# A change to a kernel

A Trainium2 kernel in Tile. Each change is traced through the code before it is run; then its result is given, and at the end why.

## The inputs

From the reference program:

~~~python
D_MODEL = 1024
BATCH = 1
SEQ = 512
DEPTH = 2
DEC_BATCH = 1
DEC_SEQ = 512
PAST_LEN = 128
ATT_HEADS = 8
ATT_KV_HEADS = 2
ATT_GROUP = ATT_HEADS // ATT_KV_HEADS
ATT_HEAD_DIM = 64
WINDOW = 128
ATT_BLOCK = 128
ROPE_THETA = 500000.0
ROPE_DIM = ATT_HEAD_DIM // 4
HG_HEADS = 8
HG_KEY_DIM = 64
HG_VAL_DIM = 64
HG_CHUNK = 64
D_FF = 4 * D_MODEL
ALPHA = (2 * DEPTH) ** 0.25
BETA = (8 * DEPTH) ** -0.25
LN_EPS = 1e-5
RMS_EPS = 1e-6
ATT_Q = ATT_HEADS * ATT_HEAD_DIM
ATT_KV = ATT_KV_HEADS * ATT_HEAD_DIM
HG_K = HG_HEADS * HG_KEY_DIM
HG_V = HG_HEADS * HG_VAL_DIM
SPLIT_SIZES = (ATT_Q, ATT_KV, ATT_KV, HG_K, HG_K, HG_K, HG_V, HG_V, D_MODEL, D_MODEL)
D_IN = sum(SPLIT_SIZES)
kernel_name = 'hybrid_gated_swa_hgrn2_encoder'
_drawn_inputs = setup_inputs
def setup_inputs(seed: int = 0) -> dict:
    key = jax.random.key(seed)
    ks = jax.random.split(key, 16)
    n = jax.random.normal
    f32 = jnp.float32
    return {
        'x_prompt': n(ks[0], (BATCH, SEQ, D_MODEL), f32),
        'x_sample': n(ks[1], (DEC_BATCH, DEC_SEQ, D_MODEL), f32),
        'w_in': n(ks[2], (DEPTH, D_MODEL, D_IN), f32) * D_MODEL ** -0.5,
        'att_sink': n(ks[3], (DEPTH, ATT_HEADS), f32) * 0.5,
        'hgrn_lb': n(ks[4], (DEPTH, 2, HG_K), f32) * 0.5,
        'hgrn_norm_g': 1.0 + 0.02 * n(ks[5], (DEPTH, HG_VAL_DIM), f32),
        'w_proj_att': n(ks[6], (DEPTH, ATT_Q, D_MODEL), f32) * ATT_Q ** -0.5,
        'w_proj_hgrn': n(ks[7], (DEPTH, HG_V, D_MODEL), f32) * HG_V ** -0.5,
        'w_out': n(ks[8], (DEPTH, D_MODEL, D_MODEL), f32) * (D_MODEL ** -0.5 * BETA),
        'ln1_g': 1.0 + 0.02 * n(ks[9], (DEPTH, D_MODEL), f32),
        'ln1_b': 0.02 * n(ks[10], (DEPTH, D_MODEL), f32),
        'w_ff1': n(ks[11], (DEPTH, D_MODEL, D_FF), f32) * D_MODEL ** -0.5,
        'w_ff2': n(ks[12], (DEPTH, D_FF, D_MODEL), f32) * (D_FF ** -0.5 * BETA),
        'ln2_g': 1.0 + 0.02 * n(ks[13], (DEPTH, D_MODEL), f32),
        'ln2_b': 0.02 * n(ks[14], (DEPTH, D_MODEL), f32),
    }
def setup_inputs(seed=0):
    import zlib
    import numpy as np
    out = dict(_drawn_inputs(seed))
    spreads = {}
    factors = {'att_sink': 8.0, 'hgrn_lb': 6.963, 'hgrn_norm_g': 8.0}
    for name, (base, spread) in spreads.items():
        noise = np.random.default_rng([zlib.crc32(name.encode()), seed]).standard_normal(out[name].shape)
        drawn = base * np.exp(spread * noise) if base else spread * noise
        out[name] = __import__('jax').numpy.asarray(drawn.astype(out[name].dtype))
    for name, factor in factors.items():
        out[name] = (out[name] * factor).astype(out[name].dtype)
    return out
~~~

## The kernel

This version passes the check below.

~~~python
from contextlib import ExitStack
import numpy as np
import concourse.bass as bass
import concourse.tile as tile
from concourse import mybir
from concourse._compat import with_exitstack
F32 = mybir.dt.float32
F32R = mybir.dt.float32r
U8 = mybir.dt.uint8
AF = mybir.ActivationFunctionType
ALU = mybir.AluOpType
AX = mybir.AxisListType
PSUM = bass.MemoryType.PSUM
DEPTH = 2
D = 1024
SEQ = 512
NG = 2
P = 128
KT = D // P
DFF = 4 * D
ALPHA = (2 * DEPTH) ** 0.25
LN_EPS = 1e-5
RMS_EPS = 1e-6
NEG = -1.0e30
ROPE_THETA = 500000.0
ROPE_DIM = 16
C_AQ, C_AK, C_AV = 0, 512, 640
C_HQ, C_FF, C_FB, C_HI, C_HG = 768, 1280, 1792, 2304, 2816
C_GA, C_GB = 3328, 4352
K_COS, K_SIN, K_MASK, K_ID, K_ONE, K_END = 0, 512, 1024, 1408, 1536, 1664
LEVELS = (1, 2, 4, 8, 16, 32, 64)
SHORT = LEVELS[:5]
CHUNKS = ((0, 1, 2), (3, 2, 1))
M_END = (1 + len(SHORT)) * 32
def shape_constants():
    half = ROPE_DIM // 2
    inv = np.power(
        np.float32(ROPE_THETA),
        -np.arange(0, ROPE_DIM, 2, dtype=np.float32) / np.float32(ROPE_DIM),
    ).astype(np.float32)
    ang = np.arange(SEQ, dtype=np.float32)[None, :] * inv[:, None]
    c = np.zeros((P, K_END), np.float32)
    m = np.zeros((P, M_END), np.float32)
    c[:, K_COS:K_COS + SEQ] = 1.0
    for r in range(P):
        d = r % 64
        if d < ROPE_DIM:
            c[r, K_COS:K_COS + SEQ] = np.cos(ang[d % half])
            c[r, K_SIN:K_SIN + SEQ] = np.sin(ang[d % half]) * (-1.0 if d < half else 1.0)
    q = np.arange(P)[:, None]
    j = np.arange(P)[None, :]
    c[:, K_MASK:K_MASK + P] = np.where(j >= q, 0.0, NEG)
    c[:, K_MASK + 2 * P:K_MASK + 3 * P] = np.where(j <= q, 0.0, NEG)
    c[:, K_ID:K_ID + P] = np.eye(P, dtype=np.float32)
    c[:, K_ONE:K_ONE + P] = np.where(q // 64 == j // 64, 1.0 / 64.0, 0.0)
    s = np.arange(P)[:, None]
    r = s % 32
    i = np.arange(32)[None, :]
    m[:, :32] = r == i
    for n, h in enumerate(SHORT):
        m[:, (n + 1) * 32:(n + 2) * 32] = (r // (2 * h) == i // (2 * h)) & (r // h != i // h)
    return c, m
@with_exitstack
def tile_encoder_trunk(
    ctx: ExitStack,
    tc: tile.TileContext,
    x_prompt, x_sample, w_in, att_sink, hgrn_lb, hgrn_norm_g, w_proj_att, w_proj_hgrn,
    w_out, ln1_g, ln1_b, w_ff1, w_ff2, ln2_g, ln2_b, cst, msk,
    y_prompt, y_sample,
):
    nc = tc.nc
    glob = ctx.enter_context(tc.tile_pool(name="glob", bufs=1))
    psum = ctx.enter_context(tc.tile_pool(name="psum", bufs=4, space=PSUM))
    dram = ctx.enter_context(tc.tile_pool(name="dram", bufs=1, space=bass.MemoryType.DRAM))
    xin = [x_prompt[0], x_sample[0]]
    yout = [y_prompt[0], y_sample[0]]
    x_res = dram.tile([NG * SEQ, D], F32, name="x_res")
    o_sp = [dram.tile([8, P, NG * SEQ], F32, name=f"o_sp{l}") for l in range(DEPTH)]
    gates = [dram.tile([2, KT, P, NG * SEQ], F32, name=f"gates{l}") for l in range(DEPTH)]
    def mm_ps():
        return psum.tile([P, 512], F32, tag="mm", name="mm")
    def sm_ps():
        return psum.tile([P, 512], F32, tag="sm", name="sm")
    def raw_tile():
        return glob.tile([P, 1024], F32, tag="raw", name="raw", bufs=3)
    def w_tile():
        return glob.tile([P, 2, 1024], F32R, tag="w", name="w", bufs=3)
    def slots(pool):
        return lambda: pool.tile([P, 2048], F32R, tag="X", name="X", bufs=8)
    ident = glob.tile([P, P], F32, name="ident")
    nc.scalar.dma_start(ident, cst[:, K_ID:K_ID + P])
    def split(hi, lo, src, eng=None, first=None):
        (first or nc.scalar.copy)(hi, src)
        (eng or nc.gpsimd).tensor_tensor(lo, src, hi.bitcast(F32), op=ALU.subtract)
    def pool_copy(dst, src):
        nc.gpsimd.tensor_scalar(dst, src, 1.0, None, op0=ALU.mult)
    def load_w(srcs, first=None, second=None):
        raw = raw_tile()
        rv = raw.rearrange("p (k n) -> p k n", n=P)
        k = 0
        for s in srcs:
            n = s.shape[0] // P
            nc.sync.dma_start(rv[:, k:k + n, :], s.rearrange("(k p) n -> p k n", p=P))
            k += n
        w = w_tile()
        split(w[:, 0, :k * P], w[:, 1, :k * P], raw[:, :k * P], second, first)
        return w.rearrange("p a (k n) -> p a k n", n=P)
    def mm3(ps, steps):
        n = len(steps)
        for i, (ah, al, bh, bl) in enumerate(steps):
            nc.tensor.matmul(ps, ah, bh, start=(i == 0), stop=False)
            nc.tensor.matmul(ps, ah, bl, start=False, stop=False)
            nc.tensor.matmul(ps, al, bh, start=False, stop=(i == n - 1))
    class Fm:
        def __init__(self, alloc):
            self.t = {
                (g, q, a): alloc().rearrange("p (k t) -> p k t", t=SEQ)
                for g in range(NG) for q in range(2) for a in range(2)
            }
        def at(self, g, k, a):
            return self.t[g, k // 4, a][:, k % 4, :]
        def put(self, j, nat):
            g, t0 = divmod(j * P, SEQ)
            for q in range(2):
                ps = sm_ps()
                for k in range(4):
                    nc.tensor.transpose(
                        ps[:, k * P:(k + 1) * P], nat[:, (4 * q + k) * P:(4 * q + k + 1) * P], ident
                    )
                pv = ps.rearrange("p (k t) -> p k t", t=P)
                hi = self.t[g, q, 0][:, :, t0:t0 + P]
                nc.scalar.copy(hi, pv)
                nc.vector.tensor_tensor(
                    self.t[g, q, 1][:, :, t0:t0 + P], pv, hi.bitcast(F32), op=ALU.subtract
                )
    def project(w, x, g, ks=range(KT)):
        ps = mm_ps()
        mm3(ps, [(w[:, 0, i], w[:, 1, i], x.at(g, k, 0), x.at(g, k, 1)) for i, k in enumerate(ks)])
        return ps
    def layer_norm(y, gb, st):
        s6 = st.tile([P, 2, nc.vector.BN_STATS_DIM], F32, tag="s6", name="s6", bufs=2)
        for n in range(2):
            nc.vector.bn_stats(s6[:, n], y[:, n * 512:(n + 1) * 512])
        mv = st.tile([P, nc.vector.BN_AGGR_DIM], F32, tag="mv", name="mv", bufs=2)
        nc.vector.bn_aggr(mv, s6)
        rs = st.tile([P, 1], F32, tag="rs", name="rs", bufs=2)
        nc.scalar.activation(out=rs, in_=mv[:, 1:2], func=AF.Sqrt, bias=LN_EPS)
        nc.vector.reciprocal(rs, rs)
        nb = st.tile([P, 1], F32, tag="nb", name="nb", bufs=2)
        nc.vector.tensor_scalar(nb, mv[:, 0:1], rs, -1.0, op0=ALU.mult, op1=ALU.mult)
        a, b = y[:, :512], y[:, 512:]
        nc.scalar.activation(out=b, in_=b, func=AF.Identity, bias=nb, scale=rs)
        nc.vector.scalar_tensor_tensor(a, a, mv[:, 0:1], gb[0][0], op0=ALU.subtract, op1=ALU.mult)
        nc.vector.tensor_tensor(b, b, gb[0][1], op=ALU.mult)
        nc.vector.scalar_tensor_tensor(a, a, rs, gb[1][0], op0=ALU.mult, op1=ALU.add)
        nc.gpsimd.tensor_tensor(b, b, gb[1][1], op=ALU.add)
    def gate_maker(l, x, pool):
        todo = [(w, m) for w in range(2) for m in range(KT)]
        def gate(n=1):
            for _ in range(n):
                if not todo:
                    return
                which, m = todo.pop(0)
                c0 = (C_GA, C_GB)[which] + m * P
                w = load_w([w_in[l][:, c0:c0 + P]])
                for g in range(NG):
                    gt = pool.tile([P, SEQ], F32, tag="gt", name="gt", bufs=2)
                    nc.scalar.activation(out=gt, in_=project(w, x, g), func=AF.Sigmoid)
                    nc.sync.dma_start(gates[l][which, m][:, g * SEQ:(g + 1) * SEQ], gt)
                    yield
        return gate
    def hgrn(l, x, gate):
        with tc.tile_pool(name=f"hg{l}", bufs=1) as hp:
            mk = hp.tile([P, M_END], U8, name="mk")
            mk_raw = raw_tile()
            nc.sync.dma_start(mk_raw[:, :M_END], msk)
            nc.vector.tensor_copy(mk, mk_raw[:, :M_END])
            ones = hp.tile([P, P], F32R, name="ones")
            nc.sync.dma_start(mk_raw[:, P * 2:P * 3], cst[:, K_ONE:K_ONE + P])
            nc.vector.tensor_copy(ones, mk_raw[:, P * 2:P * 3])
            bd = [hp.tile([P, 2, SEQ], F32, name=f"bd{g}") for g in range(NG)]
            near = [hp.tile([P, 4, 2, 32], F32, name=f"near{g}") for g in range(NG)]
            at = [hp.tile([P, 4, 2, P], F32, name=f"at{g}") for g in range(NG)]
            st = [hp.tile([P, 2, 3, P], F32, name=f"st{g}") for g in range(NG)]
            for t in bd + near + at + st:
                nc.gpsimd.memset(t, 0.0)
            def t2k(dt=F32):
                return hp.tile([P, SEQ], dt, tag="t2k", name="t2k", bufs=5)
            def prep(p, u):
                for col in (C_FF, C_FB, C_HQ, C_HI, C_HG):
                    if l == 0 and p == 0 and col == C_FF:
                        w = w_first
                    else:
                        w = load_w(
                            [w_in[l][:, col + p * P:col + (p + 1) * P]],
                            *((nc.vector.tensor_copy, nc.vector) if l == 0 and p == 0 and col in (C_FB,) else ()),
                        )
                    for g in range(NG):
                        ps = project(w, x, g)
                        r = u[g]
                        if col in (C_FF, C_FB):
                            d = int(col == C_FB)
                            if not d:
                                r["f"] = hp.tile([P, 2, SEQ], F32, tag="F", name="F", bufs=3)
                                r["k"] = hp.tile([P, 2, SEQ], F32, tag="K", name="K", bufs=4)
                            f = r["f"][:, 1 - d]
                            nc.scalar.activation(out=f, in_=ps, func=AF.Sigmoid)
                            if l:
                                nc.gpsimd.tensor_scalar(
                                    f, f, oml[:, d, p:p + 1], lb[:, d, p:p + 1], op0=ALU.mult, op1=ALU.add
                                )
                            nc.gpsimd.tensor_scalar(r["k"][:, d], f, -1.0, 1.0, op0=ALU.mult, op1=ALU.add)
                        elif col == C_HQ:
                            sg = t2k()
                            nc.scalar.activation(out=sg, in_=ps, func=AF.Sigmoid)
                            q = t2k()
                            nc.vector.scalar_tensor_tensor(
                                q, ps, 0.125, sg, op0=ALU.mult, op1=ALU.mult
                            )
                            r["q"] = hp.tile([P, 2, SEQ], F32, tag="Q", name="Q", bufs=4)
                            nc.vector.tensor_tensor(
                                r["q"], q.unsqueeze(1).to_broadcast([P, 2, SEQ]), r["f"], op=ALU.mult
                            )
                            r["q0"] = q
                        elif col == C_HI:
                            vt = t2k()
                            nc.scalar.copy(vt, ps)
                            ps = sm_ps()
                            for c in range(4):
                                s = slice(c * P, (c + 1) * P)
                                nc.tensor.transpose(ps[:, s], vt[:, s], ident)
                            v = hp.tile([P, 4, P], F32, tag="V", name="V", bufs=2)
                            nc.scalar.copy(v, ps)
                            r["v"] = v
                        else:
                            sg = t2k()
                            nc.scalar.activation(out=sg, in_=ps, func=AF.Sigmoid)
                            hg = hp.tile([P, SEQ], F32, tag="hg", name="hg", bufs=2)
                            nc.vector.tensor_tensor(hg, ps, sg, op=ALU.mult)
                            r["hg"] = hg
                        yield
            def keys(r, h):
                return bass.AP(
                    r["k"].tensor, r["k"].offset, [list(r["k"].ap[0]), [2 * h, SEQ // (2 * h)], [SEQ + h, 2], [1, h]]
                )
            def queries(r, h):
                return bass.AP(
                    r["q"].tensor, r["q"].offset, [list(r["q"].ap[0]), [2 * h, SEQ // (2 * h)], [SEQ + h, 2], [1, h]]
                )
            def spread(g, src):
                for e in range(2):
                    hs = slice(64 * e, 64 * e + 64)
                    dst = bd[g][hs, e, :]
                    if len(src.shape) == 4:
                        dst = dst.rearrange("p (n x h) -> p n x h", x=2, h=src.shape[3])
                    if e:
                        nc.vector.tensor_copy(dst, src[hs])
                    else:
                        nc.scalar.copy(dst, src[hs])
            def quads(g, lhs, swap):
                ps = sm_ps()
                for c in range(4):
                    for i in range(4):
                        o = c * P + 32 * (i ^ swap)
                        nc.tensor.matmul(
                            ps[32 * i:32 * i + 32, c * 64:(c + 1) * 64].rearrange("p (e t) -> p e t", e=2),
                            lhs(c, i), bd[g][:, :, o:o + 32], start=True, stop=True,
                            tile_position=(0, 32 * i),
                        )
                return ps
            def keep(g, ps, n):
                nc.vector.copy_predicated(
                    near[g].rearrange("p c e t -> p (c e) t"),
                    mk[:, n * 32:(n + 1) * 32].unsqueeze(1).to_broadcast([P, 8, 32]),
                    ps[:, :256].rearrange("p (c t) -> p c t", t=32),
                )
            def opening(g, r):
                kd = r["kd"] = hp.tile([P, SEQ], F32, tag="kx", name="kd", bufs=2)
                nc.vector.tensor_tensor(kd, r["k"][:, 0], r["k"][:, 1], op=ALU.add)
                spread(g, r["q0"])
            def diagonal(g, r):
                kd = r["kd"]
                keep(g, quads(g, lambda c, i: kd[:, c * P + 32 * i:c * P + 32 * i + 32], 0), 0)
            def short(g, r, n, h):
                spread(g, queries(r, h))
                kx = hp.tile([P, SEQ], F32, tag="kx", name="kx", bufs=2)
                nc.scalar.copy(kx.rearrange("p (n x h) -> p n x h", x=2, h=h), keys(r, h))
                ps = quads(g, lambda c, i: kx[:, c * P + 32 * i:c * P + 32 * i + 32], 0)
                keep(g, ps, n + 1)
            def middle(g, r):
                spread(g, queries(r, 32))
                ps = quads(
                    g, lambda c, i: r["k"][:, i % 2, c * P + 32 * i:c * P + 32 * i + 32], 1
                )
                A, N = at[g], near[g]
                for i in range(4):
                    hs = slice(32 * i, 32 * i + 32)
                    o = 32 * (i ^ 1)
                    eng = nc.scalar.copy if i % 2 else nc.vector.tensor_copy
                    eng(
                        A[hs, :, :, o:o + 32].rearrange("p c e t -> p (c e) t"),
                        ps[hs, :256].rearrange("p (c t) -> p c t", t=32),
                    )
                    nc.vector.tensor_copy(A[hs, :, :, hs], N[hs])
            def far(g, r):
                spread(g, queries(r, 64))
                ps = sm_ps()
                for c in range(4):
                    for d in range(2):
                        hs = slice(64 * d, 64 * d + 64)
                        o = c * P + 64 * (1 - d)
                        nc.tensor.matmul(
                            ps[hs, c * P:(c + 1) * P].rearrange("p (e t) -> p e t", e=2),
                            r["k"][:, d, c * P + 64 * d:c * P + 64 * d + 64],
                            bd[g][:, :, o:o + 64], start=True, stop=True,
                        )
                for d in range(2):
                    hs = slice(64 * d, 64 * d + 64)
                    nc.scalar.copy(
                        at[g][hs, :, :, 64 - 64 * d:128 - 64 * d].rearrange("p c e t -> p (c e) t"),
                        ps[hs].rearrange("p (c t) -> p c t", t=64),
                    )
            def grow(r, h):
                nb = SEQ // (2 * h)
                t = r["f"]
                qx = queries(r, h)
                tq = bass.AP(
                    t.tensor, t.offset + 1, [list(t.ap[0]), [2, nb], [2 * nb - 1, 2], [0, h]]
                )
                nc.vector.tensor_tensor(qx, qx, tq, op=ALU.mult)
                tv = t.rearrange("p d (n two) -> p d n two", two=2)
                for d in range(2):
                    kv = r["k"][:, d].rearrange("p (n two h) -> p n two h", two=2, h=h)[:, :, d]
                    nc.vector.tensor_tensor(
                        kv, kv, tv[:, 1 - d, :, 1 - d].unsqueeze(2).to_broadcast([P, nb, h]), op=ALU.mult
                    )
                nt = hp.tile([P, 2, nb], F32, tag=f"tot{h}", name="tot", bufs=2)
                nc.vector.tensor_tensor(nt, tv[:, :, :, 0], tv[:, :, :, 1], op=ALU.mult)
                r["f"] = nt
            def turn(g, d, r):
                ps = sm_ps()
                for i, c in enumerate(CHUNKS[d]):
                    nc.tensor.transpose(
                        ps[:, i * P:(i + 1) * P], r["k"][:, d, c * P:(c + 1) * P], ident
                    )
                kn = hp.tile([P, 3, P], F32, tag="kn", name="kn", bufs=2)
                (nc.vector.tensor_copy if d else nc.scalar.copy)(kn, ps[:, :3 * P])
                return kn
            def states(g, d, r, kn):
                S, v = st[g], r["v"]
                ps = sm_ps()
                for i, c in enumerate(CHUNKS[d]):
                    for e in range(2):
                        hs = slice(64 * e, 64 * e + 64)
                        nc.tensor.matmul(
                            ps[hs, i * 64:(i + 1) * 64], kn[:, i, hs], v[:, c, hs], start=True, stop=True
                        )
                for i, c in enumerate(CHUNKS[d]):
                    for e in range(2):
                        hs = slice(64 * e, 64 * e + 64)
                        dst = S[hs, d, i, hs]
                        src = ps[hs, i * 64:(i + 1) * 64]
                        if i == 0:
                            nc.vector.tensor_copy(dst, src)
                        else:
                            nc.vector.scalar_tensor_tensor(
                                dst, S[hs, d, i - 1, hs], r["f"][hs, 1 - d, c:c + 1], src,
                                op0=ALU.mult, op1=ALU.add,
                            )
            def finish(g, r):
                A, S, v = at[g], st[g], r["v"]
                po = sm_ps()
                for c in range(4):
                    s = slice(c * P, (c + 1) * P)
                    near_mm = [
                        (po[64 * e:64 * e + 64, s], v[:, c, 64 * e:64 * e + 64], A[:, c, e]) for e in range(2)
                    ]
                    state_mm = [
                        (po[:, s], S[:, d, i], r["q"][:, 1 - d, s])
                        for d, i in ((0, c - 1), (1, 2 - c)) if i >= 0
                    ]
                    for first, second in ((near_mm, state_mm),) if c % 2 == 0 else ((state_mm, near_mm),):
                        whole = len(first) if first is near_mm else 1
                        for i, (out, lhs, rhs) in enumerate(first):
                            nc.tensor.matmul(out, lhs, rhs, start=(i < whole), stop=False)
                        whole = len(second) if second is near_mm else 1
                        for i, (out, lhs, rhs) in enumerate(second):
                            nc.tensor.matmul(out, lhs, rhs, start=False, stop=(i >= len(second) - whole))
                sq = t2k()
                nc.scalar.activation(out=sq, in_=po, func=AF.Square)
                parts = [t2k(F32R) for _ in range(2)]
                nc.scalar.copy(parts[0], sq)
                nc.vector.tensor_tensor(parts[1], sq, parts[0].bitcast(F32), op=ALU.subtract)
                o = t2k()
                nc.vector.scalar_tensor_tensor(
                    o, po, normg[:, l:l + 1], r["hg"], op0=ALU.mult, op1=ALU.mult
                )
                r["o"], r["sq"] = o, parts
            def norm(p, u):
                rstd = []
                for r in u:
                    pm = sm_ps()
                    for a in range(2):
                        nc.tensor.matmul(pm, ones, r["sq"][a], start=(a == 0), stop=(a == 1))
                    rstd.append(t2k())
                    nc.scalar.activation(out=rstd[-1], in_=pm, func=AF.Ln, bias=RMS_EPS)
                for g, r in enumerate(u):
                    nc.scalar.activation(out=rstd[g], in_=rstd[g], func=AF.Exp, scale=-0.5)
                    nc.vector.tensor_tensor(r["o"], r["o"], rstd[g], op=ALU.mult)
                    nc.sync.dma_start(o_sp[l][4 + p][:, g * SEQ:(g + 1) * SEQ], r["o"])
            def units(p, u, prev):
                for g in range(NG):
                    opening(g, u[g])
                if prev:
                    norm(p - 1, prev)
                for g in range(NG):
                    diagonal(g, u[g])
                yield
                for n, h in enumerate(LEVELS):
                    for g in range(NG):
                        if h < 32:
                            short(g, u[g], n, h)
                        elif h == 32:
                            middle(g, u[g])
                        else:
                            far(g, u[g])
                        grow(u[g], h)
                    yield
                kn = None
                for g in range(NG):
                    for d in range(2):
                        nxt = turn(g, d, u[g])
                        if kn is not None:
                            states(*kn)
                        kn = (g, d, u[g], nxt)
                states(*kn)
                yield
                for g in range(NG):
                    finish(g, u[g])
                yield
            def blank():
                return [dict() for _ in range(NG)]
            u = blank()
            for _ in prep(0, u):
                pass
            prev = None
            for p in range(4):
                nu = blank()
                weave(units(p, u, prev), prep(p + 1, nu) if p < 3 else gate(5))
                prev, u = u, nu
            norm(3, prev)
    def weave(main, fill):
        for _ in main:
            next(fill, None)
        for _ in fill:
            pass
    def attention(l, x, gate):
        with tc.tile_pool(name=f"at{l}", bufs=1) as ap:
            tab = ap.tile([P, K_ID], F32, name="tab")
            nc.sync.dma_start(tab, cst[:, :K_ID])
            cos, sin = tab[:, K_COS:K_COS + SEQ], tab[:, K_SIN:K_SIN + SEQ]
            mask = tab[:, K_MASK:K_MASK + 3 * P]
            part = [ap.tile([P, SEQ], F32, name=f"part{i}") for i in range(2)]
            for t in part:
                nc.gpsimd.memset(t, 0.0)
            next_part = [0]
            def t2k():
                return ap.tile([P, SEQ], F32, tag="t2k", name="t2k", bufs=4)
            def rope_dup(ps, scale):
                q = t2k()
                nc.scalar.activation(out=q, in_=ps, func=AF.Copy, scale=scale)
                pr = part[next_part[0]]
                next_part[0] ^= 1
                for r in range(0, P, 64):
                    nc.sync.dma_start(pr[r:r + 8], q[r + 8:r + 16])
                    nc.sync.dma_start(pr[r + 8:r + 16], q[r:r + 8])
                t = t2k()
                nc.vector.tensor_tensor(t, pr, sin, op=ALU.mult)
                nc.vector.tensor_tensor(q, q, cos, op=ALU.mult)
                dup = []
                for e in range(2):
                    hs, os = slice(64 * e, 64 * e + 64), slice(64 - 64 * e, 128 - 64 * e)
                    z = ap.tile([P, SEQ], F32, tag="dup", name="dup", bufs=6)
                    nc.vector.tensor_tensor(z[hs], q[hs], t[hs], op=ALU.add)
                    nc.sync.dma_start(z[os], z[hs])
                    dup.append(z)
                return dup
            kst, vn, qst = {}, {}, {}
            def prep_k():
                w = load_w([w_in[l][:, C_AK:C_AK + P]])
                for g in range(NG):
                    for e, z in enumerate(rope_dup(project(w, x, g), 1.0)):
                        for a in range(2):
                            kst[g, e, a] = ap.tile([P, SEQ], F32R, name=f"kst{g}{e}{a}")
                        nc.scalar.copy(kst[g, e, 0], z)
                        nc.vector.tensor_tensor(
                            kst[g, e, 1], z, kst[g, e, 0].bitcast(F32), op=ALU.subtract
                        )
            def prep_v():
                w = load_w([w_in[l][:, C_AV:C_AV + P]])
                for g in range(NG):
                    vt = t2k()
                    nc.scalar.copy(vt, project(w, x, g))
                    ps = sm_ps()
                    for c in range(4):
                        s = slice(c * P, (c + 1) * P)
                        nc.tensor.transpose(ps[:, s], vt[:, s], ident)
                    vn[g] = ap.tile([P, 4, P], F32, name=f"vn{g}")
                    nc.scalar.copy(vn[g], ps)
            def prep_q(p):
                w = load_w([w_in[l][:, C_AQ + p * P:C_AQ + (p + 1) * P]])
                for g in range(NG):
                    qst[p, g] = []
                    for e, z in enumerate(rope_dup(project(w, x, g), 0.125)):
                        t = ap.tile([P, SEQ], F32R, tag="qs", name="qs", bufs=8)
                        nc.scalar.copy(t, z)
                        os = slice(64 - 64 * e, 128 - 64 * e)
                        nc.vector.tensor_tensor(t[os], z[os], t[os].bitcast(F32), op=ALU.subtract)
                        qst[p, g].append(t)
            def span(b):
                k0, k1 = max(b - 1, 0), min(b + 2, 4)
                return k0, k1, (k1 - k0) * P
            def scores(p, g):
                kv, qs = p // 2, qst[p, g]
                m = ap.tile([P, 3, 8], F32, tag="m", name="m", bufs=2)
                den = ap.tile([P, 2, 8], F32, tag="den", name="den", bufs=2)
                sc = {}
                for e in range(2):
                    h = l * 8 + 2 * p + e
                    for b in range(4):
                        k0, k1, n = span(b)
                        i = 4 * e + b
                        ps = sm_ps()
                        for a in range(2):
                            nc.tensor.matmul(
                                ps[:, :n], qs[e][:, b * P:(b + 1) * P],
                                kst[g, kv, a][:, k0 * P:k1 * P], start=(a == 0), stop=(a == 1),
                            )
                        s = ap.tile([P, 3 * P], F32, tag="s", name="s", bufs=16)
                        mo = (k0 - b + 1) * P
                        nc.vector.tensor_tensor_reduce(
                            s[:, :n], ps[:, :n], mask[:, mo:mo + n], 1.0,
                            sink[:, h:h + 1], ALU.add, ALU.max, m[:, 0, i:i + 1],
                        )
                        sc[e, b] = s
                nc.vector.tensor_scalar(m[:, 1], m[:, 0], -1.0, None, op0=ALU.mult)
                for e in range(2):
                    h = l * 8 + 2 * p + e
                    es = slice(4 * e, 4 * e + 4)
                    nc.vector.tensor_scalar(m[:, 2, es], m[:, 1, es], sink[:, h:h + 1], None, op0=ALU.add)
                nc.scalar.activation(out=m[:, 2], in_=m[:, 2], func=AF.Exp)
                for b in range(4):
                    n = span(b)[2]
                    for e in range(2):
                        i = 4 * e + b
                        nc.scalar.activation(
                            out=sc[e, b][:, :n], in_=sc[e, b][:, :n], func=AF.Exp,
                            bias=m[:, 1, i:i + 1], accum_out=den[:, 0, i:i + 1],
                        )
                nc.vector.tensor_tensor(den[:, 0], den[:, 0], m[:, 2], op=ALU.add)
                nc.vector.reciprocal(den[:, 1], den[:, 0])
                return sc, den
            def values(p, g, sc, den):
                kv = p // 2
                po = sm_ps()
                def turn(b):
                    n = span(b)[2]
                    pts = []
                    for e in range(2):
                        i = 4 * e + b
                        s = sc[e, b]
                        nc.vector.tensor_scalar(
                            s[:, :n], s[:, :n], den[:, 1, i:i + 1], None, op0=ALU.mult
                        )
                        ps = sm_ps()
                        for c in range(0, n, P):
                            nc.tensor.transpose(ps[:, c:c + P], s[:, c:c + P], ident)
                        pt = ap.tile([P, 3 * P], F32, tag="pt", name="pt", bufs=4)
                        nc.scalar.copy(pt[:, :n], ps[:, :n])
                        pts.append(pt)
                    return pts
                def weigh(b, pts):
                    k0, k1, n = span(b)
                    for c in range(k1 - k0):
                        for e in range(2):
                            nc.tensor.matmul(
                                po[64 * e:64 * e + 64, b * P:(b + 1) * P],
                                vn[g][:, k0 + c, 64 * kv:64 * kv + 64], pts[e][:, c * P:(c + 1) * P],
                                start=(c == 0), stop=(c == k1 - k0 - 1),
                            )
                pts = turn(0)
                for b in range(4):
                    nxt = turn(b + 1) if b < 3 else None
                    weigh(b, pts)
                    pts = nxt
                o = ap.tile([P, SEQ], F32, tag="o", name="o", bufs=2)
                nc.scalar.copy(o, po)
                nc.sync.dma_start(o_sp[l][p][:, g * SEQ:(g + 1) * SEQ], o)
            fill = gate(16)
            prep_k()
            prep_q(0)
            prep_v()
            next(fill, None)
            todo = [(p, g) for p in range(4) for g in range(NG)]
            live = {}
            for i, (p, g) in enumerate(todo):
                if i == 0:
                    live[0] = scores(p, g)
                if g == 0 and p < 3:
                    prep_q(p + 1)
                if i + 1 < len(todo):
                    live[i + 1] = scores(*todo[i + 1])
                values(p, g, *live.pop(i))
            for _ in fill:
                pass
    xpool = tc.tile_pool(name="X0", bufs=1)
    a_tile = slots(xpool.__enter__())
    xT = Fm(a_tile)
    with tc.tile_pool(name="x0", bufs=1) as x0:
        xs = []
        for j in range(8):
            if j == 4:
                w_first = load_w([w_in[0][:, C_FF:C_FF + P]], pool_copy)
            t = x0.tile([P, D], F32, name=f"x0{j}")
            g, r = divmod(j, 4)
            (nc.scalar if j % 2 else nc.sync).dma_start(t, xin[g][r * P:(r + 1) * P, :])
            xs.append(t)
        for j in range(8):
            xT.put(j, xs[j])
    sink = glob.tile([P, DEPTH * 8], F32, name="sink")
    nc.sync.dma_start(
        sink, att_sink.rearrange("l h -> (l h)").unsqueeze(0).to_broadcast([P, DEPTH * 8])
    )
    normg = glob.tile([P, DEPTH], F32, name="normg")
    for h in range(2):
        nc.sync.dma_start(normg[64 * h:64 * h + 64, :], hgrn_norm_g.rearrange("l e -> e l"))
    lb = glob.tile([P, 2, 4], F32, name="lb")
    oml = glob.tile([P, 2, 4], F32, name="oml")
    def lower_bounds():
        lbraw = raw_tile()[:, :DEPTH * 8].rearrange("p (l d q) -> p l d q", l=DEPTH, d=2)
        for l in range(DEPTH):
            for d in range(2):
                nc.sync.dma_start(lbraw[:, l, d, :], hgrn_lb[l, d].rearrange("(p q) -> q p", q=P))
        lmx = glob.tile([P, 2, 4], F32, name="lmx")
        lex = glob.tile([P, 2, 2, 4], F32, name="lex")
        nc.vector.tensor_tensor(lmx, lbraw[:, 0], lbraw[:, 1], op=ALU.max)
        for l in range(DEPTH):
            nc.vector.tensor_tensor(lex[:, l], lbraw[:, l], lmx, op=ALU.subtract)
        nc.scalar.activation(out=lex, in_=lex, func=AF.Exp)
        nc.vector.tensor_tensor(lmx, lex[:, 0], lex[:, 1], op=ALU.add)
        nc.vector.reciprocal(lmx, lmx)
        nc.vector.tensor_tensor(lb, lex[:, 1], lmx, op=ALU.mult)
        nc.vector.tensor_scalar(oml, lb, -1.0, 1.0, op0=ALU.mult, op1=ALU.add)
    def x_rows(l, j):
        g, r = divmod(j, 4)
        if l == 0:
            return xin[g][r * P:(r + 1) * P, :]
        return x_res[j * P:(j + 1) * P, :]
    for l in range(DEPTH):
        last = l == DEPTH - 1
        with tc.tile_pool(name=f"gt{l}", bufs=1) as gpool:
            gate = gate_maker(l, xT, gpool)
            hgrn(l, xT, gate)
            if not last:
                lower_bounds()
            attention(l, xT, gate)
        w_hg = [load_w([w_proj_hgrn[l][:, m * P:(m + 1) * P]]) for m in range(2)]
        oT = Fm(a_tile)
        for k in (4, 5, 6, 7, 0, 1, 2, 3):
            raw = raw_tile()
            nc.sync.dma_start(raw, o_sp[l][k])
            for g in range(NG):
                src = raw[:, g * SEQ:(g + 1) * SEQ]
                hi = oT.at(g, k, 0)
                nc.scalar.copy(hi, src)
                nc.vector.tensor_tensor(oT.at(g, k, 1), src, hi.bitcast(F32), op=ALU.subtract)
        xnext = tc.tile_pool(name=f"X{l + 1}", bufs=1, side=("right", "left")[l % 2])
        c_tile = slots(xnext.__enter__())
        with tc.tile_pool(name=f"ff{l}", bufs=1) as fp:
            def acc_tile():
                return fp.tile([P, D], F32, tag="acc", name="acc", bufs=8)
            def t512():
                return fp.tile([P, 512], F32, tag="t512", name="t512", bufs=5)
            mx = Fm(c_tile)
            branch = []
            for which, wp, ks in ((1, w_proj_hgrn, range(4, 8)), (0, w_proj_att, range(4))):
                for m_ in range(KT):
                    if which and m_ < len(w_hg):
                        w = w_hg[m_]
                    else:
                        w = load_w([wp[l][:, m_ * P:(m_ + 1) * P]])
                    if which:
                        branch.append(acc_tile())
                    for g in range(NG):
                        s = slice(g * SEQ, (g + 1) * SEQ)
                        gt = t512()
                        nc.sync.dma_start(gt, gates[l][which, m_][:, s])
                        ps = project(w, oT, g, ks)
                        b = branch[m_][:, s]
                        if which:
                            nc.vector.tensor_tensor(b, ps, gt, op=ALU.mult)
                            continue
                        nc.vector.tensor_tensor(gt, ps, gt, op=ALU.mult)
                        nc.vector.tensor_tensor(b, b, gt, op=ALU.add)
                        hi = mx.at(g, m_, 0)
                        nc.scalar.copy(hi, b)
                        nc.vector.tensor_tensor(mx.at(g, m_, 1), b, hi.bitcast(F32), op=ALU.subtract)
            def load_rows(src, eng=None, early=False):
                raw = raw_tile()
                nc.sync.dma_start(raw, src)
                t = w_tile() if early else a_tile().rearrange("p (a n) -> p a n", a=2)
                split(t[:, 0], t[:, 1], raw, eng)
                return t
            def load_ln(gain, bias):
                gb = []
                for v in (gain, bias):
                    hs = []
                    for n in range(2):
                        t = t512()
                        nc.sync.dma_start(
                            t, v[l, n * 512:(n + 1) * 512].unsqueeze(0).to_broadcast([P, 512])
                        )
                        hs.append(t)
                    gb.append(hs)
                return gb
            wo = [load_rows(w_out[l][k * P:(k + 1) * P, :], (nc.vector, nc.gpsimd)[k % 2]) for k in range(KT)]
            gb = load_ln(ln1_g, ln1_b)
            acc = []
            x1 = Fm(c_tile)
            lead = 2
            pend = {}
            def out_proj(j, n, k):
                if k == 0:
                    pend[j, n] = mm_ps()
                g, r = divmod(j, 4)
                ts = slice(r * P, (r + 1) * P)
                h = slice(n * 512, (n + 1) * 512)
                mh, ml = mx.at(g, k, 0)[:, ts], mx.at(g, k, 1)[:, ts]
                wh, wl = wo[k][:, 0, h], wo[k][:, 1, h]
                nc.tensor.matmul(pend[j, n], mh, wh, start=(k == 0), stop=False)
                nc.tensor.matmul(pend[j, n], ml, wh, start=False, stop=False)
                nc.tensor.matmul(pend[j, n], mh, wl, start=False, stop=(k == KT - 1))
            for j in range(8):
                y = acc_tile()
                nc.sync.dma_start(y, x_rows(l, j))
                if j == 0:
                    for k in range(KT):
                        for i in range(lead):
                            for n in range(2):
                                out_proj(i, n, k)
                for n in range(2):
                    h = slice(n * 512, (n + 1) * 512)
                    if j >= lead:
                        for k in range(KT):
                            out_proj(j, n, k)
                    nc.vector.scalar_tensor_tensor(
                        y[:, h], y[:, h], ALPHA, pend.pop((j, n)), op0=ALU.mult, op1=ALU.add
                    )
                layer_norm(y, gb, fp)
                acc.append(y)
                if j >= 4:
                    x1.put(j - 4, acc[j - 4])
            for j in range(8 - 4, 8):
                x1.put(j, acc[j])
            def ff1(f):
                w = load_w([w_ff1[l][:, f * P:(f + 1) * P]])
                hd = a_tile().rearrange("p (a g t) -> p a g t", a=2, g=NG)
                for g in range(NG):
                    ps = project(w, x1, g)
                    t = t512()
                    nc.scalar.activation(out=t, in_=ps, func=AF.Relu)
                    nc.vector.tensor_tensor(t, t, t, op=ALU.mult)
                    nc.scalar.copy(hd[:, 0, g], t)
                    nc.vector.tensor_tensor(
                        hd[:, 1, g], t, hd[:, 0, g].bitcast(F32), op=ALU.subtract
                    )
                return hd
            def ff2(j, fs, hid, w2, first):
                g, r = divmod(j, 4)
                ts = slice(r * P, (r + 1) * P)
                for n in range(2):
                    h = slice(n * 512, (n + 1) * 512)
                    ps = mm_ps()
                    mm3(ps, [
                        (hid[f][:, 0, g, ts], hid[f][:, 1, g, ts], w2[f][:, 0, h], w2[f][:, 1, h])
                        for f in fs
                    ])
                    nc.vector.scalar_tensor_tensor(
                        acc[j][:, h], acc[j][:, h], ALPHA if first else 1.0, ps,
                        op0=ALU.mult, op1=ALU.add,
                    )
            def load_w2(f, eng=None, early=False):
                return load_rows(w_ff2[l][f * P:(f + 1) * P, :], eng, early)
            NF = DFF // P
            hid, w2 = {}, {}
            for f in (0, 1):
                hid[f] = ff1(f)
                w2[f] = load_w2(f)
            for f0 in range(0, NF - 4, 2):
                nxt = (f0 + 2, f0 + 3)
                for f in nxt:
                    hid[f] = ff1(f)
                if f0 < NF - 6:
                    for f in nxt:
                        w2[f] = load_w2(f)
                for j in range(8):
                    ff2(j, (f0, f0 + 1), hid, w2, f0 == 0)
            fs = tuple(range(NF - 4, NF))
            for f in fs[2:]:
                hid[f] = ff1(f)
            for f in fs:
                w2[f] = load_w2(f, (nc.vector, nc.gpsimd)[f % 2], f < fs[2])
            gb = load_ln(ln2_g, ln2_b)
            if not last:
                xT = Fm(c_tile)
            def close(j):
                layer_norm(acc[j], gb, fp)
                g, r = divmod(j, 4)
                if last:
                    for n in range(2):
                        h = slice(n * 512, (n + 1) * 512)
                        (nc.sync, nc.scalar)[n].dma_start(yout[g][r * P:(r + 1) * P, h], acc[j][:, h])
                else:
                    nc.sync.dma_start(x_res[j * P:(j + 1) * P, :], acc[j])
                    xT.put(j, acc[j])
            for j in range(8):
                ff2(j, fs, hid, w2, False)
                if j >= 3:
                    close(j - 3)
            for j in range(8 - 3, 8):
                close(j)
        xpool.__exit__(None, None, None)
        xpool, a_tile = xnext, c_tile
    xpool.__exit__(None, None, None)
_INS = ['x_prompt', 'x_sample', 'w_in', 'att_sink', 'hgrn_lb', 'hgrn_norm_g', 'w_proj_att',
        'w_proj_hgrn', 'w_out', 'ln1_g', 'ln1_b', 'w_ff1', 'w_ff2', 'ln2_g', 'ln2_b']
_OUTS = [((1, 512, 1024), 'float32'), ((1, 512, 1024), 'float32')]
def kernel(**inputs):
    import numpy as _np
    import concourse.bacc as _bacc
    import concourse.tile as _tile
    from concourse import mybir as _mybir
    from concourse.bass_utils import run_bass_kernel_spmd as _run
    nc = _bacc.Bacc("TRN2", target_bir_lowering=False, num_devices=1)
    arrays, args = {}, []
    named = [(name, _np.ascontiguousarray(inputs[name])) for name in _INS]
    named += list(zip(("cst", "msk"), shape_constants()))
    for name, a in named:
        arrays[f"in_{name}_dram"] = a
        args.append(nc.dram_tensor(f"in_{name}_dram", a.shape, _mybir.dt.from_np(a.dtype), kind="ExternalInput").ap())
    for i, (shape, dtype) in enumerate(_OUTS):
        dt = _mybir.dt.from_np(_np.dtype(dtype))
        args.append(nc.dram_tensor(f"out_{i}_dram", shape, dt, kind="ExternalOutput").ap())
    with _tile.TileContext(nc) as tc:
        tile_encoder_trunk(tc, *args)
    r = _run(nc, [arrays], core_ids=[0])
    got = tuple(r.results[0][f"out_{i}_dram"] for i in range(len(_OUTS)))
    return got
~~~

## The check

Each version is built for the chip and then run in the instruction-level simulator with its race detector on. The run must end, and the outputs must be finite and agree with the reference within bounds. A version can fail by a data race, a semaphore race, a deadlock, NaN or inf, wrong values, a read of memory that it has not written, or a refusal by the build. The simulator fills memory that was never written with NaN and refuses most reads of bytes that still belong to an earlier tile. Tile gives a tile its slot at its first write; tiles of one tag take their slots in the order in which the code first writes them, while other ready work may be reordered; a deadlock over slots is found when the kernel is built.

## Change 1, to the kernel above

~~~diff
--- before.py
+++ after.py
@@ -29,9 +29,9 @@
 C_GA, C_GB = 3328, 4352
 K_COS, K_SIN, K_MASK, K_ID, K_ONE, K_END = 0, 512, 1024, 1408, 1536, 1664
 LEVELS = (1, 2, 4, 8, 16, 32, 64)
-SHORT = LEVELS[:5]
+SHORT = LEVELS[1:5]
 CHUNKS = ((0, 1, 2), (3, 2, 1))
-M_END = (1 + len(SHORT)) * 32
+M_END = len(SHORT) * 32
 def shape_constants():
     half = ROPE_DIM // 2
     inv = np.power(
@@ -56,9 +56,8 @@
     s = np.arange(P)[:, None]
     r = s % 32
     i = np.arange(32)[None, :]
-    m[:, :32] = r == i
     for n, h in enumerate(SHORT):
-        m[:, (n + 1) * 32:(n + 2) * 32] = (r // (2 * h) == i // (2 * h)) & (r // h != i // h)
+        m[:, n * 32:(n + 1) * 32] = (r // (2 * h) == i // (2 * h)) & (r // h != i // h)
     return c, m
 @with_exitstack
 def tile_encoder_trunk(
@@ -186,6 +185,37 @@
                 nc.gpsimd.memset(t, 0.0)
             def t2k(dt=F32):
                 return hp.tile([P, SEQ], dt, tag="t2k", name="t2k", bufs=5)
+            def pairs(r, vt):
+                ox = hp.tile([P, SEQ], F32, tag="ox", name="ox", bufs=2)
+                for n in range(2):
+                    w = t2k()
+                    if n:
+                        swapped = bass.AP(
+                            r["k"].tensor, r["k"].offset + SEQ + 1,
+                            [list(r["k"].ap[0]), [2, SEQ // 2], [-SEQ - 1, 2]],
+                        )
+                        nc.vector.tensor_tensor(
+                            w.rearrange("p (n x) -> p n x", x=2), queries(r, 1)[:, :, :, 0], swapped, op=ALU.mult
+                        )
+                    else:
+                        nc.vector.tensor_tensor(w, r["k"][:, 0], r["k"][:, 1], op=ALU.add)
+                        nc.vector.tensor_tensor(w, w, r["q0"], op=ALU.mult)
+                    hi, lo = t2k(F32R), w.bitcast(F32R)
+                    nc.scalar.copy(hi, w)
+                    nc.vector.tensor_tensor(lo, w, hi.bitcast(F32), op=ALU.subtract)
+                    ps = sm_ps()
+                    nc.tensor.matmul(ps, ones, hi, start=True, stop=False)
+                    nc.tensor.matmul(ps, ones, lo, start=False, stop=True)
+                    if n:
+                        v = bass.AP(vt.tensor, vt.offset + 1, [list(vt.ap[0]), [2, SEQ // 2], [-1, 2]])
+                        nc.vector.scalar_tensor_tensor(
+                            w.rearrange("p (n x) -> p n x", x=2), ps.rearrange("p (n x) -> p n x", x=2),
+                            64.0, v, op0=ALU.mult, op1=ALU.mult,
+                        )
+                        nc.gpsimd.tensor_tensor(ox, ox, w, op=ALU.add)
+                    else:
+                        nc.vector.scalar_tensor_tensor(ox, ps, 64.0, vt, op0=ALU.mult, op1=ALU.mult)
+                r["ox"] = ox
             def prep(p, u):
                 for col in (C_FF, C_FB, C_HQ, C_HI, C_HG):
                     if l == 0 and p == 0 and col == C_FF:
@@ -201,7 +231,7 @@
                         if col in (C_FF, C_FB):
                             d = int(col == C_FB)
                             if not d:
-                                r["f"] = hp.tile([P, 2, SEQ], F32, tag="F", name="F", bufs=3)
+                                r["f"] = hp.tile([P, 2, SEQ], F32, tag="F", name="F", bufs=2)
                                 r["k"] = hp.tile([P, 2, SEQ], F32, tag="K", name="K", bufs=4)
                             f = r["f"][:, 1 - d]
                             nc.scalar.activation(out=f, in_=ps, func=AF.Sigmoid)
@@ -232,6 +262,7 @@
                             v = hp.tile([P, 4, P], F32, tag="V", name="V", bufs=2)
                             nc.scalar.copy(v, ps)
                             r["v"] = v
+                            pairs(r, vt)
                         else:
                             sg = t2k()
                             nc.scalar.activation(out=sg, in_=ps, func=AF.Sigmoid)
@@ -274,19 +305,12 @@
                     mk[:, n * 32:(n + 1) * 32].unsqueeze(1).to_broadcast([P, 8, 32]),
                     ps[:, :256].rearrange("p (c t) -> p c t", t=32),
                 )
-            def opening(g, r):
-                kd = r["kd"] = hp.tile([P, SEQ], F32, tag="kx", name="kd", bufs=2)
-                nc.vector.tensor_tensor(kd, r["k"][:, 0], r["k"][:, 1], op=ALU.add)
-                spread(g, r["q0"])
-            def diagonal(g, r):
-                kd = r["kd"]
-                keep(g, quads(g, lambda c, i: kd[:, c * P + 32 * i:c * P + 32 * i + 32], 0), 0)
             def short(g, r, n, h):
                 spread(g, queries(r, h))
                 kx = hp.tile([P, SEQ], F32, tag="kx", name="kx", bufs=2)
                 nc.scalar.copy(kx.rearrange("p (n x h) -> p n x h", x=2, h=h), keys(r, h))
                 ps = quads(g, lambda c, i: kx[:, c * P + 32 * i:c * P + 32 * i + 32], 0)
-                keep(g, ps, n + 1)
+                keep(g, ps, n)
             def middle(g, r):
                 spread(g, queries(r, 32))
                 ps = quads(
@@ -386,14 +410,15 @@
                         whole = len(second) if second is near_mm else 1
                         for i, (out, lhs, rhs) in enumerate(second):
                             nc.tensor.matmul(out, lhs, rhs, start=False, stop=(i >= len(second) - whole))
+                o = t2k()
+                nc.vector.tensor_tensor(o, po, r["ox"], op=ALU.add)
                 sq = t2k()
-                nc.scalar.activation(out=sq, in_=po, func=AF.Square)
+                nc.scalar.activation(out=sq, in_=o, func=AF.Square)
                 parts = [t2k(F32R) for _ in range(2)]
                 nc.scalar.copy(parts[0], sq)
                 nc.vector.tensor_tensor(parts[1], sq, parts[0].bitcast(F32), op=ALU.subtract)
-                o = t2k()
                 nc.vector.scalar_tensor_tensor(
-                    o, po, normg[:, l:l + 1], r["hg"], op0=ALU.mult, op1=ALU.mult
+                    o, o, normg[:, l:l + 1], r["hg"], op0=ALU.mult, op1=ALU.mult
                 )
                 r["o"], r["sq"] = o, parts
             def norm(p, u):
@@ -410,13 +435,11 @@
                     nc.sync.dma_start(o_sp[l][4 + p][:, g * SEQ:(g + 1) * SEQ], r["o"])
             def units(p, u, prev):
                 for g in range(NG):
-                    opening(g, u[g])
+                    grow(u[g], 1)
                 if prev:
                     norm(p - 1, prev)
-                for g in range(NG):
-                    diagonal(g, u[g])
                 yield
-                for n, h in enumerate(LEVELS):
+                for n, h in enumerate(LEVELS[1:]):
                     for g in range(NG):
                         if h < 32:
                             short(g, u[g], n, h)
~~~

### Trace

1. The diff, hunk by hunk.
   - `SHORT = LEVELS[1:5]` (2, 4, 8, 16) and `M_END = len(SHORT) * 32` = 128. The `r == i` mask goes and the remaining mask columns shift down by 64.
   - New `pairs(r, vt)`: tag `ox` (bufs 2), three kinds of access to `t2k` (5 slots), and two `sm_ps()` tiles per call (tag `sm`, 4 banks).
   - Tag `F` goes from 3 to 2 slots.
   - The `C_HI` branch calls `pairs(r, vt)` after the copy into `v`.
   - `opening` and `diagonal` go, and `keep(g, ps, n)` takes the new mask index.
   - `finish` adds `r["ox"]` to `po` first, then squares and scales `o` in place.
   - `units` starts with `grow(u[g], 1)` and loops over `LEVELS[1:]`, one yield fewer.

2. Masks. `enumerate(LEVELS[1:])` gives n = 0..3 for h = 2, 4, 8, 16, and `keep` reads `mk[:, n * 32:(n + 1) * 32]`, columns 0..127. `msk` is 128 wide, so `mk_raw[:, :M_END]` covers 0..127 and the `ones` load covers 256..383 of the same raw tile. No overlap, and the indices agree. `near` keeps its zero diagonal and its h = 1 places at the memset value, so `A` omits those pairs, which `ox` now carries.

3. Arithmetic of `pairs`. `ones` is 1/64 within each 64-block, so the matmul times 64.0 gives the head sum in every row. For n = 0 it is (k0 + k1)·q0, times `vt` at the same token. For n = 1, `queries(r, 1)[:, :, :, 0]` picks q[0, 2n] and q[1, 2n+1]; `swapped` starts at SEQ + 1 with steps 2 and -SEQ-1, so it gives k[1, 2n+1] and k[0, 2n]; `v` gives tokens 2n+1 and 2n. The partner of each token is right. `queries` and `k` are still at level 0, because `grow(u, 1)` comes only in `units`.

4. Operands. Does `lo = w.bitcast(F32R)` destroy its input? The subtract reads and writes the same element, after the copy into `hi`. VectorE reads one PSUM tensor in each `scalar_tensor_tensor`. The GpSimd add touches only `ox` and `w`, both SBUF. Nothing is refused here.

5. Tag `F` with 2 slots. After `prep(0)` two are live. `grow(u[g], 1)` reads both and replaces `r["f"]` by `tot1` before the first yield, so fill step 1 finds slots that earlier code releases. This closes.

6. Where do the fill steps fall? `units` now yields after grow/norm (1), after h = 2, 4, 8, 16, 32, 64 (2..7), after the states (8) and after `finish` (9). `prep` yields FF 1-2, FB 3-4, HQ 5-6, HI 7-8, HG 9-10. So in `weave(units(0), prep(1))`, HI for g = 0 is written after `far`, and HI for g = 1 after the states, both before `finish(0, u)`.

7. What does HI of unit 1 wait for? `V` has `bufs=2`, both held by unit 0: `finish` reads `v[:, c, ...]`. So `nc.scalar.copy(v, ps)` for unit 1, g = 0 gets its slot only after `finish(0)` of g = 0. Its transposes have already filled an `sm` bank, which stays held. The kernel before the change has that too: two such banks, one per g, leaving two for turn, states and `po`.

8. What does `pairs` add? `ox` has `bufs=2`, also held by unit 0 until `nc.vector.tensor_tensor(o, po, r["ox"], op=ALU.add)` in `finish`. The n = 0 product `scalar_tensor_tensor(ox, ps, 64.0, vt, ...)` is the first write of the new `ox`, so it waits, and its `ps` stays held. The n = 1 `ps` is read into `w`, which needs no `ox`, so that bank drains; the GpSimd add then waits with `w` and `vt` held.

9. Count of `sm` banks, unit 1 against unit 0:
   - HI g = 0: transpose bank held (1), n = 0 bank held (2), n = 1 bank transient (3, back to 2).
   - Turn and states of unit 0: two banks left. Each turn drains into `kn` and each state bank into `st`; these pass one after another.
   - HI g = 1: transpose bank held (3), n = 0 bank held (4).
   - n = 1 of g = 1: a fifth bank is wanted. All four are held.

10. Can `t2k` stop the fourth bank from being reached, or free one? At HI g = 1, live tiles are `vt` and `w` of g = 0, q0 of g = 1, the new `vt`, and the new `w`: five. The n = 0 product reads q0 for the last time, so its slot goes to `hi`. The matmuls then fill the fourth bank. The n = 1 pass gets `w` and `hi` from the slots that the n = 0 matmuls release. `t2k` neither blocks the fourth bank nor releases one.

11. Who can free an `sm` bank? Two wait for `V` slots and two for `ox` slots. Those come free only when `finish(g, u[g])` of unit 0 has read them. `finish` begins with `po = sm_ps()`, whose first write comes after the n = 1 bank of g = 1 in tag order, and which in any case finds no bank free. Is any reordering able to give `po` a bank first? Tiles of one tag are first written in code order, so `po` cannot pass the HI tiles. The cycle is: bank → `V`/`ox` slot → `finish(0)` → bank.

12. Does unit 0 itself get this far? `prep(0)` runs with empty `V` and `ox` tags, so both slots of each are handed out without waiting and its banks drain. The cycle first appears in the weave of p = 0 with `prep(1)`, in layer 0.

13. `finish` briefly: `o`, `sq` and two parts per g, with `p0` of g = 1 waiting on the `pm` matmul of g = 0. That matmul needs only an `sm` bank and the parts, so it would close were the banks available. The in-place square-then-scale of `o` is a tracked write after read.

14. Weighing. The arithmetic, masks and operands hold. The bank count does not: four `sm` banks are held by readers waiting for `V` and `ox`, and `po`, which would release those, needs a bank. It follows from code order alone, on every schedule, and should be met at the build's slot allocation before any value is computed. The forecast is a deadlock.

Verdict before the run: it deadlocks (chance of passing: 4 in 100).

### Result

The version deadlocked.

~~~text
DeadlockException: Deadlock detected!
Tile V_1168 (needed by I-1169, InstTensorCopy from kernel.py::263) is waiting for a slot of tag 'V' (without tag= or offset=, a tile's tag is its name) of pool 'hg0' (bufs=2); all of that tag's slots are held by V_475, V_530.
Tile ox_1170 (needed by I-1180, InstTensorScalarPtr from kernel.py::217) is waiting for a slot of tag 'ox' (without tag= or offset=, a tile's tag is its name) of pool 'hg0' (bufs=2); all of that tag's slots are held by ox_477, ox_532.
Tile sm_1317 (needed by I-1318, InstMatmult from kernel.py::207) is waiting for a slot of tag 'sm' (without tag= or offset=, a tile's tag is its name) of pool 'psum' (bufs=4); all of that tag's slots are held by sm_1163, sm_1177, sm_1294, sm_1308.
Tile kx_1578 (needed by I-1579, InstTensorCopy from kernel.py::311) is waiting for a slot of tag 'kx' (without tag= or offset=, a tile's tag is its name) of pool 'hg0' (bufs=2); all of that tag's slots are held by kx_1495, kx_1522.
Tile tot_2351 (needed by I-2352, InstTensorTensor from kernel.py::362) is waiting for a slot of tag 'tot2' of pool 'hg0' (bufs=2); all of that tag's slots are held by tot_1518, tot_1545.
Tile mm_1969 (needed by I-1970, InstMatmult from kernel.py::110) is waiting for a slot of tag 'mm' (without tag= or offset=, a tile's tag is its name) of pool 'psum' (bufs=4); all of that tag's slots are held by mm_1375, mm_1404, mm_1802, mm_1897.
Tile w_2465 (needed by I-2466, InstTensorCopy from kernel.py::92) is waiting for a slot of tag 'w' (without tag= or offset=, a tile's tag is its name) of pool 'glob' (bufs=3); all of that tag's slots are held by w_1966, w_2205, w_2294.
Tile raw_3036 (needed by I-3037, InstDMACopy from kernel.py::102) is waiting for a slot of tag 'raw' (without tag= or offset=, a tile's tag is its name) of pool 'glob' (bufs=3); all of that tag's slots are held by raw_2463, raw_2630, raw_2797.
[cut]
~~~

## Trying a fix

Steps 8 to 11 found it: `sm_1317` is the fifth bank; `sm_1163`, `sm_1177`, `sm_1294`, `sm_1308` wait on V (`V_1168`) and ox (`ox_1170`). The n = 0 product must drain elsewhere; a wider `ox` tag would cost scarce SBUF, so the sum is kept in `t2k`.

~~~diff
--- before.py
+++ after.py
@@ -213,7 +213,9 @@
                             64.0, v, op0=ALU.mult, op1=ALU.mult,
                         )
-                        nc.gpsimd.tensor_tensor(ox, ox, w, op=ALU.add)
+                        nc.gpsimd.tensor_tensor(total, total, w, op=ALU.add)
                     else:
-                        nc.vector.scalar_tensor_tensor(ox, ps, 64.0, vt, op0=ALU.mult, op1=ALU.mult)
+                        nc.vector.scalar_tensor_tensor(w, ps, 64.0, vt, op0=ALU.mult, op1=ALU.mult)
+                        total = w
+                nc.scalar.copy(ox, total)
                 r["ox"] = ox
             def prep(p, u):
~~~

Both `pairs` banks now drain without `ox`; only the two transpose banks wait, leaving two for `po`. The risk is `t2k`: at n = 1 of g = 1 the g = 0 total, `vt`, the new total, `w` and `hi` fill exactly five slots. In `finish`, the first `o` frees an `ox` slot and then a total, so `parts` can proceed. No SBUF is added. Hidden faults in the negative-step patterns or the values remain possible. Chance of passing: 83 in 100.

The patched version was refused by the build.

~~~text
DOES NOT COMPILE: [INTERNAL_ERROR] [NCC_INLA001] Unhandled exception with message: === BIR verification failed ===
Reason: Instruction output is consumed by FP32r matmult I-486 but is not rounded to FP32r
Instruction: I-479
Opcode: TensorTensor
Instruction Source: (TensorTensor: I-479)Source Kernel "kernel:"File "kernel.py",line 201
Output index: 0
Argument AP:
Access Pattern: [[512,128],[1,512]]
Offset: 0
Memory Location: {t2k_478}@SB<0,173568>(128x2048)#Internal DebugInfo: <t2k_478||[128, 512]>
[cut]
~~~

### A second try, on top of the first

The first try's cause stands as traced: slot allocation now completes, and a refusal that the deadlock hid shows. `I-479` writes `t2k_478`, the fp32 `w` of `pairs`, through a TensorTensor, and matmul `I-486` reads those bytes as FP32r. The change made them one tile with `w.bitcast(F32R)`; rounding in the later subtract does not excuse the fp32 write. Rounding `w` itself would lose the remainder, so `lo` needs its own F32R tile. A sixth `t2k` tile would not fit: at n = 1, `q0` or the total of the other g, `vt`, the total, `w` and `hi` fill five. Tag `kx` has two slots of the same size, unused between the h = 16 level and the next unit. Both passes share the mended line; `parts` in `finish` already has separate F32R tiles.

~~~diff
--- before.py
+++ after.py
@@ -201,5 +201,6 @@
                         nc.vector.tensor_tensor(w, r["k"][:, 0], r["k"][:, 1], op=ALU.add)
                         nc.vector.tensor_tensor(w, w, r["q0"], op=ALU.mult)
-                    hi, lo = t2k(F32R), w.bitcast(F32R)
+                    hi = t2k(F32R)
+                    lo = hp.tile([P, SEQ], F32R, tag="kx", name="kx", bufs=2)
                     nc.scalar.copy(hi, w)
                     nc.vector.tensor_tensor(lo, w, hi.bitcast(F32), op=ALU.subtract)
~~~

Each FP32r operand of `pairs` now comes from a tile written only as F32R. HI falls after `far` and after the states, so unit 0's `kx` tiles precede `lo` in tag order; each `lo` is released by its matmul, which needs nothing from `finish`. The `t2k` peak stays at five and SBUF does not grow. What remains is a refusal of a negative-step pattern or an unseen value fault; both look unlikely. Chance of passing: 86 in 100.

The patched version passed the check.

The run confirms the two patches together: slot allocation completes, the FP32r refusal is gone and the values agree; it was not run on a chip. The first patch breaks the cycle over slots. The second computes the same `lo` in a tile of its own, so it removes the build's refusal; no run showed a wrong value there. Each `pairs` call gains a copy, and `lo` now queues behind `short` in tag `kx`. Four `ox` slots would be another place to mend; "scarce SBUF" was not tested. The first patch was run alone and was refused; the second was not run without the first.

## Why change 1 failed

The deciding rule stands in the check above: tiles of one tag are first written in code order, so `po` cannot overtake the banks asked for by `prep`. Before the change `ox` did not exist: the diagonal was computed inside its own unit by `quads`, and `keep` drained each bank into `near`, which needs no new slot. Of the `sm` banks, only the transpose banks waited for the older unit, two at most.

The second fault has its own rule, given by the build's message: an output that an FP32r matmul consumes must be rounded to FP32r. The verifier applies it to an earlier fp32 write of the same tile even when a later write through `bitcast(F32R)` comes before the matmul. The removed diagonal used plain fp32 operands, and `parts` in `finish` has F32R tiles of its own, so neither broke this rule.

On a chip. The build stops while the instructions are being ordered, so no program exists and nothing reaches a chip.

The trace in hindsight. Steps 9 to 11 decided the deadlock, and the message shows the same count. The recount agrees: nine yields now against ten before, `C_HI` at fill steps 7 and 8, `finish` before yield 9, five `t2k` tiles live. Step 10's answer is borne out, since the waiter is the product after the fourth bank. Step 4's "Nothing is refused here" is false, and so is step 14's "The arithmetic, masks and operands hold" as to the operands: the build refused the fp32 write behind `w.bitcast(F32R)`, a fault that the deadlock hid. The patched version keeps five `t2k` slots and passes, so the tail of `finish` in step 13 closes there, with the new totals also in that tag. The masks and the arithmetic of steps 2 and 3 agree with the passing values.

To carry over. When a software-pipelined stage gains a tile whose first write drains a PSUM bank, count its slots for both units in flight, then count the banks held until the older unit's last reader, which may itself need a bank of that tag. Check too that the writes to the operand's tile before an FP32r matmul are rounded to FP32r, an fp32 write that a rounded one later covers included. Earlier tiles of the same slot do not count: the `kx` slots held fp32 tiles, and the patched version passes. A deadlock can hide that refusal.
